# A change to a kernel

A Trainium2 kernel in Tile. Each change is traced through the code before it is run; then its result is given, and at the end why.

## The inputs

From the reference program:

~~~python
D_MODEL = 1024
BATCH = 1
SEQ = 1024
DEPTH = 1
N_MEM = 256
D_MIX = D_MODEL
ML_HEADS = 4
ML_DH = D_MIX // 2 // ML_HEADS
ML_W = ML_HEADS * ML_DH
ML_CHUNK = 64
CONV_W = 4
FX_HEADS = 8
FX_DH = (D_MIX - ML_W) // FX_HEADS
FX_W = FX_HEADS * FX_DH
Q_BLOCK = 128
X_HEADS = 4
X_DH = D_MODEL // X_HEADS
D_FF = 4 * D_MODEL
EPS = 1e-6
IN_SIZES = (2 * ML_W, ML_W, ML_W, ML_HEADS, ML_HEADS, FX_W, FX_W, FX_W, FX_HEADS)
IN_COLS = 4 * ML_W + 2 * ML_HEADS + 3 * FX_W + FX_HEADS
kernel_name = "hymba_mlstm_fox_hybrid"
_drawn_inputs = setup_inputs
def setup_inputs(seed: int = 0) -> dict:
    key = jax.random.key(seed)
    ks = jax.random.split(key, 24)
    f32 = jnp.float32
    def w(k, shape, fan_in):
        return jax.random.normal(k, shape, f32) * (fan_in ** -0.5)
    def gain(k, shape):
        return 1.0 + 0.1 * jax.random.normal(k, shape, f32)
    def small(k, shape):
        return 0.01 * jax.random.normal(k, shape, f32)
    return {
        "x": jax.random.normal(ks[0], (BATCH, SEQ, D_MODEL), f32),
        "mem": jax.random.normal(ks[1], (BATCH, N_MEM, D_MODEL), f32),
        "ln1": gain(ks[2], (DEPTH, D_MODEL)),
        "w_in": w(ks[3], (DEPTH, D_MODEL, IN_COLS), D_MODEL),
        "ml_conv_w": w(ks[4], (DEPTH, CONV_W, 2 * ML_W), CONV_W),
        "ml_conv_b": small(ks[5], (DEPTH, 2 * ML_W)),
        "ml_b_i": small(ks[6], (DEPTH, ML_HEADS)),
        "ml_b_f": 3.0 + 0.1 * jax.random.normal(ks[7], (DEPTH, ML_HEADS), f32),
        "ml_norm": gain(ks[8], (DEPTH, ML_W)),
        "fx_b_f": 3.0 + 0.1 * jax.random.normal(ks[9], (DEPTH, FX_HEADS), f32),
        "w_out": w(ks[10], (DEPTH, D_MIX, D_MODEL), D_MIX),
        "ln_x": gain(ks[11], (DEPTH, D_MODEL)),
        "ln_mem": gain(ks[12], (DEPTH, D_MODEL)),
        "w_xq": w(ks[13], (DEPTH, D_MODEL, D_MODEL), D_MODEL),
        "w_xkv": w(ks[14], (DEPTH, D_MODEL, 2 * D_MODEL), D_MODEL),
        "w_xo": w(ks[15], (DEPTH, D_MODEL, D_MODEL), D_MODEL),
        "ln2": gain(ks[16], (DEPTH, D_MODEL)),
        "w_ff1": w(ks[17], (DEPTH, D_MODEL, D_FF), D_MODEL),
        "w_ff2": w(ks[18], (DEPTH, D_FF, D_MODEL), D_FF),
        "ln_f": gain(ks[19], (D_MODEL,)),
    }
def setup_inputs(seed=0):
    import zlib
    import numpy as np
    out = dict(_drawn_inputs(seed))
    spreads = {}
    factors = {'ml_conv_b': 8.0,
     'ml_b_i': 64.0,
     'ml_b_f': 30.192,
     'fx_b_f': 31.696,
     'ln_x': 5.23,
     'ln_mem': 3.704}
    for name, (base, spread) in spreads.items():
        noise = np.random.default_rng([zlib.crc32(name.encode()), seed]).standard_normal(out[name].shape)
        drawn = base * np.exp(spread * noise) if base else spread * noise
        out[name] = __import__('jax').numpy.asarray(drawn.astype(out[name].dtype))
    for name, factor in factors.items():
        out[name] = (out[name] * factor).astype(out[name].dtype)
    return out
~~~

## The kernel

This version passes the check below. Parts that the changes do not touch are left out, as marked.

~~~python
from contextlib import ExitStack, contextmanager
import numpy as np
import concourse.bass as bass
import concourse.tile as tile
from concourse import mybir
from concourse._compat import with_exitstack
F32 = mybir.dt.float32
F32R = mybir.dt.float32r
AF = mybir.ActivationFunctionType
ALU = mybir.AluOpType
PSUM = bass.MemoryType.PSUM
DRAM = bass.MemoryType.DRAM
COMPUTE = (mybir.EngineType.PE, mybir.EngineType.Activation, mybir.EngineType.DVE, mybir.EngineType.Pool)
P = 128
T = 1024
TH = 512
D = 1024
KT = D // P
# ... lines 19 to 22 left out
XH = 4
# ... lines 24 to 35 left out
def hybrid_layer(ctx: ExitStack, tc: tile.TileContext, a: dict, out: bass.AP):
    nc = tc.nc
    v, s, g = nc.vector, nc.scalar, nc.gpsimd
    pool = ctx.enter_context(tc.tile_pool(name="sb", bufs=1))
    psum = ctx.enter_context(tc.tile_pool(name="ps", bufs=1, space=PSUM))
    dram = ctx.enter_context(tc.tile_pool(name="dr", bufs=1, space=DRAM))
    count = [0]
    def name(tag):
        count[0] += 1
        return f"{tag}_{count[0]}"
    def sb(tag, shape, bufs, dt=F32):
        return pool.tile(shape, dt, tag=tag, name=name(tag), bufs=bufs)
    def act(dt=F32R):
        return sb("act", [P, 8, TH], 7, dt)
# ... lines 50 to 53 left out
    def w4(shape=(P, 1024), dt=F32):
        t = sb("w4", [P, 1024], 5, dt)[: shape[0]]
        return t.rearrange("p (a b) -> p a b", b=shape[2]) if len(shape) == 3 else t
    def z4():
        return sb("z4", [P, T + 3], 2)
    def w2(tag, n=512, dt=F32, p=P):
        return sb("r_" + tag, [P, 512], BUFS[tag], dt)[:p, :n]
    def col(tag, n=1, bufs=3):
        return sb("c_" + tag, [P, 8], bufs)[:, :n]
# ... lines 63 to 79 left out
    load = nc.sync.dma_start
# ... lines 81 to 120 left out
    def rotate(*tags):
        spare[tags] = spare.get(tags, -1) + 1
        return w2(tags[spare[tags] % len(tags)])
# ... lines 124 to 126 left out
    def weight_load(src, n=1024):
        raw = sb("wr", [P, 1024], 2)[:, :n]
        last_raw[:] = [load(raw, src)]
        return raw
    def weight_parts(raw):
        n = raw.shape[1]
        hi = sb("wh", [P, 1024], 3, F32R)[:, :n]
        lo = sb("wl", [P, 1024], 3, F32R)[:, :n]
# ... lines 135 to 168 left out
    def square_sum(acc, x, first, by=s, add=v, tag="c"):
        sq = acc if first else w2(tag)[:, : x.shape[-1]]
# ... lines 171 to 184 left out
    def to_row(dst, cols, n, at, bank=None):
# ... lines 186 to 193 left out
    def proj(w, x, tiles, kn=KT, order=None, into=None):
# ... lines 195 to 201 left out
    at = 0
# ... lines 203 to 205 left out
    kxd = dram.tile([XH, P, 2, 2, NM], F32, name="kxd")
    vxd = dram.tile([XH, P, 2, 2, NM], F32, name="vxd")
# ... lines 208 to 210 left out
    def mem_prepare():
        acc = w2("b")
        for i in range(KT // 2):
            if i == 2:
                yield
            raw = w2("f")
            load(raw.rearrange("p (k c) -> p k c", k=2), a["mem"][:, 2 * i : 2 * i + 2])
            square_sum(acc, raw, i == 0)
            hi = w2("p", dt=F32R)
# ... lines 220 to 244 left out
    raws = [sb("wr", [P, 1024], 2) for _ in range(2)]
    wg_raw = z4()[:, : KT * 16].rearrange("p (k c) -> p k c", k=KT)
    for k in range(KT):
        if k % 2 == 0:
            c = slice(k % 4 * 256, k % 4 * 256 + 512)
            load(raws[k // 4][:, c], a["w_mv"][0, k // 4, :, c])
# ... lines 251 to 258 left out
    ws = [(sb("wh", [P, 1024], 3, F32R), sb("wl", [P, 1024], 3, F32R)) for _ in range(2)] + [(w4(dt=F32R), z4()[:, :1024].bitcast(F32R))]
    ws = [both(w, lambda z: z[:, : n * WV].rearrange("p (k c) -> p k c", k=n)) for w, n in zip(ws, (3, 3, 2))]
    tiles = [[ps_tile(t)[:, :WV] for t in ts] for ts in (("mm", "tp", "m2", "tp"), ("sc", "sc", "sc"))]
    def cut_x(hf, k, n=1):
# ... lines 263 to 269 left out
    def cut_w(k):
        w = both(ws[k // 3], lambda z: z[:, k % 3, :256])
        split(*w, raws[k // 4][:, k % 4 * 256 : k % 4 * 256 + 256])
# ... lines 273 to 275 left out
    wide = [w4() for _ in range(3)]
# ... lines 277 to 281 left out
    small = w4()
# ... lines 283 to 346 left out
    on = w4((GW, T))
# ... lines 348 to 355 left out
        for hf in range(2):
# ... lines 357 to 360 left out
        for hf in range(2):
# ... lines 362 to 365 left out
        for hf in range(2):
# ... lines 367 to 377 left out
    def gate_cols():
# ... lines 379 to 383 left out
        cut = (w4(dt=F32R)[:GW], w4(dt=F32R)[:GW])
# ... lines 385 to 400 left out
    def conv_silu(n, hi, lo):
        w = weights(a["w_in"][n])
        z = z4()
        g.memset(z[:, 0:3], 0.0)
        for _, hf, ps in proj(w, h, 1):
            v.tensor_tensor(out=z[:, 3 + hf * TH : 3 + hf * TH + TH], in0=ps, in1=row[:, hf * TH : hf * TH + TH], op=ALU.mult)
        y = z4()[:, :T]
# ... lines 408 to 416 left out
    def carried(hd, y):
# ... lines 418 to 420 left out
        kw = w2("b")
# ... lines 422 to 426 left out
        kh, kl = w2("d", dt=F32R), w2("e", dt=F32R)
# ... lines 428 to 432 left out
        c32 = w2("c", P)
        s.activation(c32, ps[:, P : 2 * P], AF.Copy)
        v.tensor_tensor(out=c32, in0=ps[:, 0:P], in1=c32, op=ALU.add)
        c2 = w2("p", 2 * P, F32R)
# ... lines 437 to 441 left out
    def carry(hd, q, y, m1, c, n_):
        e = w2("c")
# ... lines 444 to 447 left out
        num, den = w2("f"), w2("b")
# ... lines 449 to 453 left out
    def ml_head(hd, q, k, og, num1, den1):
# ... lines 455 to 458 left out
        for hf in range(2):
            nmb = w2("a")
            load(nmb, rows[hd : hd + 1, hf * TH : hf * TH + TH].broadcast_to([P, TH]))
            num = ov_()
            acc = den1 if hf else w2("b")
            last = 4 * hf + 3
            for j in range(4 * hf, last + 1):
# ... lines 466 to 470 left out
                wt = acc if j == 0 else w2("c")
# ... lines 472 to 475 left out
                wh, wl = w2("d", dt=F32R), w2("e", dt=F32R)
# ... lines 477 to 481 left out
            sq = w2("c")
# ... lines 483 to 486 left out
            else:
                nsb = w2("f")
# ... lines 489 to 504 left out
        for hf in range(2):
            fb = w2("a")
# ... lines 507 to 515 left out
            yh, yl = w2("y", dt=F32R), y.bitcast(F32R)
# ... lines 517 to 520 left out
    def fx_project(which, n):
        w = weights(a["w_in"][12 + 4 * which + n])
        for _, hf, ps in proj(w, h, 1):
            lo = w2("p")
            v.scalar_tensor_tensor(out=lo, in0=ps, scalar=1.0 if which else FXD ** -0.5, in1=row[:, hf * TH : hf * TH + TH], op0=ALU.mult, op1=ALU.mult)
            hi = w2("p", dt=F32R)
# ... lines 527 to 535 left out
    def ml_project(hd):
        qk = quarters(F32R) if hd % 2 else [w4(dt=F32R) for _ in range(4)]
# ... lines 538 to 547 left out
        og = w4()
        for _, hf, ps in proj(weights(a["w_in"][8 + hd]), h, 1):
# ... lines 550 to 560 left out
    for hd in range(MLH):
# ... lines 562 to 566 left out
    for _ in range(2):
# ... lines 568 to 582 left out
    def fx_step():
        if coming:
            dst, src = coming.pop(0)
            load(dst.bitcast(F32), src)
    masks = []
    def mask():
        while masks:
            nc.tensor.matmul(masks.pop(0), identb, causal, start=False, stop=True)
# ... lines 591 to 626 left out
    class Values:
# ... lines 628 to 636 left out
        def cut(self):
            c = slice(self.d0 * P, TH)
            cut_turn[0] += 1
            if cut_turn[0] % 3:
                self.p = w2("d", dt=F32R), w2("e", dt=F32R)
            else:
                t = w4(dt=F32R)
# ... lines 644 to 654 left out
    def fx_close(hd, hf, ov):
        if hd % 2 == 0:
            om[hf] = w2("f")
        rng = slice(hd % 2 * FXD, hd % 2 * FXD + FXD)
        t = w2("c")
        s.activation(t[0:FXD], ov[FXD:], AF.Copy)
        v.tensor_tensor(out=om[hf][rng], in0=ov[0:FXD], in1=t[0:FXD], op=ALU.add)
    def fx_store(hd, hf):
        hi, lo = w2("y", dt=F32R), om[hf].bitcast(F32R)
# ... lines 664 to 667 left out
    def score_parts():
        for hd in range(FXH):
            for hf in range(2):
# ... lines 671 to 673 left out
                else:
                    t = [w4((P, 2, TH)) for _ in range(2)]
# ... lines 676 to 682 left out
    def fv_load(hd):
        t = w4((P, 8, P), F32R)
# ... lines 685 to 688 left out
        for hd in range(FXH):
# ... lines 690 to 697 left out
    x1d = dram.tile([2, P, KT, TH], F32, name="x1d")
    def mix_load(k0, k1, hf):
        t = act().rearrange("p (e k) c -> p e k c", e=2)
        for p_ in range(2):
            load(t[:, p_, : k1 - k0].bitcast(F32), mix[hf, p_, :, k0:k1])
        return [(t[:, 0, k], t[:, 1, k]) for k in range(k1 - k0)]
    def mix_tile(k, hf):
        t = z4()[:, :T].bitcast(F32R).rearrange("p (e c) -> p e c", e=2)
        for p_ in range(2):
# ... lines 707 to 750 left out
    def out_unit(hf, n):
# ... lines 752 to 761 left out
        def sink(x, ps):
            v.tensor_tensor(out=x, in0=ps, in1=x, op=ALU.add)
            load(x1d[hf, :, n], x)
        return [a["w_out_a"][n]], run
    units = []
    for n in range(XH):
        units += [key_unit(2 * n), value_unit(n), key_unit(2 * n + 1)]
    units += [out_unit(hf, n) for hf in range(2) for n in range(KT)]
    sources = [(u, src) for u, (srcs, _) in enumerate(units) for src in srcs]
    raws_, cuts_, halves = [], {}, [0]
    def raw_load():
        n = len(raws_)
        if n < len(sources):
            src = sources[n][1]
            raw = sb("wr", [P, 1024], 2)[:, : src.shape[-1]]
            last_raw[:] = [load(raw, src)]
            raws_.append(raw)
    def cut_half():
# ... lines 780 to 782 left out
        if e == 0:
            cuts_.setdefault(sources[n][0], []).append(tuple(sb(t, [P, 1024], 3, F32R)[:, :c] for t in ("wh", "wl")))
# ... lines 785 to 796 left out
    def filler():
        for u, (srcs, run) in enumerate(units):
            now[0] = u
            cut_for(u)
            yield from run(cuts_.pop(u))
# ... lines 802 to 806 left out
    def slot(values, until):
        with in_order():
# ... lines 809 to 811 left out
            while ended:
                fx_close(*ended[0])
                hd, hf, _ = ended.pop(0)
# ... lines 815 to 820 left out
            while adds and not closing and len(adds) >= (LAG if x else 1):
                y = adds.pop(0)
# ... lines 823 to 837 left out
            while exped:
                exped.pop(0).scale()
# ... lines 840 to 848 left out
            elif stores:
                fx_store(*stores.pop(0)[:2])
# ... lines 851 to 859 left out
            if until and n < len(sources) and (e or sum(u >= now[0] for u, _ in sources[:n]) < 3):
# ... lines 861 to 885 left out
    for step in fill:
        n, e = divmod(halves[0], 2)
        if n < len(sources) and (e or sum(u >= now[0] for u, _ in sources[:n]) < 3):
# ... lines 889 to 895 left out
    for hf in range(2):
        hi, lo = act(), act()
        acc = w2("b")
        def full_sink(n, hf, ps):
            t = rotate("p", "d", "e")
            with tc.issue_after(last_raw[0].ins):
                got = load(t, x1d[hf, :, n])
# ... lines 903 to 905 left out
            v.tensor_tensor(out=t, in0=ps, in1=t, op=ALU.add)
            done = load(x1d[hf, :, n], t)
            split(hi[:, n], lo[:, n], t, vec[:, VEC["ln_x"] + n :][:, 0:1])
            square_sum(acc, t, n == 0)
            if hf == 1 and n == KT - 3:
                mix_done.append(done)
            if hf and n == 2:
                rsqrt_sums(acc0, rcol[:, 0:4], 4)
            if hf and n == 4:
                row_second(0)
        def row_second(hf):
            at = slice(hf * TH, hf * TH + TH)
            to_row(row[:, at], rcol[:, 4 * hf : 4 * hf + 4], 4, rowd[2:3, at])
        out_proj(a["w_out_b"], mix_fx[hf], hf, full_sink)
        h2.append((hi, lo))
        acc0 = acc
    def cross_head(hd, hf):
        q = []
        for kk in range(2):
            t = [rotate(*tags).bitcast(F32R) for tags in ((("b",), ("c",)), (("p",), ("a", "y")))[kk]]
            for _, _, ps in proj(weights(a["w_xq"][2 * hd + kk]), h2, 1, order=[(hf, 0)], into=ps_tile(("mm", "m2")[kk])):
                split(*t, ps, 1.0 / 16.0)
            q.append(t)
        kx, vx = w4(dt=F32R), w4(dt=F32R)
        with tc.issue_after(mix_done[0].ins):
            load(kx.bitcast(F32), kxd[hd].rearrange("p e k c -> p (e k c)"))
            load(vx.bitcast(F32), vxd[hd].rearrange("p e m c -> p (e m c)"))
        kx, vx = (t.rearrange("p (e k c) -> p e k c", e=2, k=2) for t in (kx, vx))
        vx_parts = (vx[:, 0], vx[:, 1])
        pts = [(w2("d", dt=F32R), w2("e", dt=F32R)) for _ in range(2)]
        pr = (w4() if hf and hd == XH - 1 else z4()[:, :T]).rearrange("p (i c) -> p i c", i=4)
        den, rden, mxc = col("den", 4), col("rden", 4), col("mx", 4)
        sps = [sc().rearrange("p (i c) -> p i c", i=2) for _ in range(2)]
        for i in range(4):
            sp = sps[i // 2]
            for kk in range(2):
                mm3(sp[:, i % 2], both(q[kk], lambda z: z[:, i * P : (i + 1) * P]), (kx[:, 0, kk], kx[:, 1, kk]), kk == 0, kk == 1)
            if i % 2:
                v.tensor_reduce(out=mxc[:, i - 1 : i + 1], in_=sp, axis=mybir.AxisListType.X, op=ALU.max, negate=True)
                v.tensor_tensor(out=mxc[:, i - 1 : i + 1], in0=mxc[:, i - 1 : i + 1], in1=rcol[:, 4 * hf + i - 1 : 4 * hf + i + 1], op=ALU.mult)
        for i in range(4):
            s.activation(pr[:, i], sps[i // 2][:, i % 2], AF.Exp, bias=mxc[:, i : i + 1], scale=rcol[:, 4 * hf + i : 4 * hf + i + 1], accum_out=den[:, i : i + 1])
        v.reciprocal(rden, den)
        for i in range(4):
            g.tensor_scalar(out=pr[:, i], in0=pr[:, i], scalar1=rden[:, i : i + 1], scalar2=1.0, op0=ALU.mult, op1=ALU.mult)
        yield
        for m in range(2):
            ps = tp()
            for i in range(4):
                nc.tensor.transpose(ps[:, i * P : (i + 1) * P], pr[:, i, m * P : (m + 1) * P], ident)
            split(*pts[m], ps)
        for kk in range(2):
            n = 2 * hd + kk
            ov = ov_()
            for m in range(2):
                mm3(ov, both(vx_parts, lambda z: z[:, m, kk * P : (kk + 1) * P]), pts[m], m == 0, m == 1)
            o_sink(n, hf, ov)
    x2d = dram.tile([P, KT // 2, 2, 2, TH], F32, name="x2d")
    ys, free = [{}, {}], []
    def y_next(n, hf):
        if not free:
            i = len(ys[0]) + len(ys[1])
            if i < 10:
                x = w4()
                free.extend((x[:, :TH], x[:, TH:]))
            else:
                free.append(w2("def"[(i - 10) % 3]))
        ys[hf][n] = free.pop(0)
    NB = 8
    ORDER = ("11", "t1", "t3", "t2", "21", "t4", "22")
    right = [dram.tile([7, P, 2, 2, TH], F32, name=f"right{b}") for b in range(NB - 1)]
    plain = dram.tile([4, P, 2, 2, TH], F32, name="plain")
    cycle = ("sc", "mm", "tp", "sc", "m2", "tp", "sc", "ov")
    def bank():
        turn[0] += 1
        return ps_tile(cycle[turn[0] % 8])
    def sub(out_, x, y, by=v):
        by.tensor_tensor(out=out_, in0=x, in1=y, op=ALU.subtract)
    def h_tile():
        t = act()
# ... lines 986 to 993 stand in the diff
    todo = {2 * b + k: (b, k, 4 * b + k, 4 * b + 2 + k) for b in range(NB) for k in range(2)}
    todo.update({p_ - XP: (0, 0, 2 * p_, 2 * p_ + 1) for p_ in range(XP)})
    cuts = {}
    def left_up(p_, group):
        if group == 0:
            raws[p_] = raw_pair(p_, *todo[p_][2:])
        r1, r2 = raws[p_]
        x11, x12, x21, x22 = r1[:, :TH], r1[:, TH:], r2[:, :TH], r2[:, TH:]
        hi, lo = (sb(t, [P, 1024], 3, F32R) for t in ("wh", "wl"))
        if group < 2:
            split(hi, lo, (r1, r2)[group])
        else:
# ... lines 1006 to 1012 stand in the diff
            s3 = thirds[p_] = w2("e") if p_ > 1 else x11
            sub(s3, x11, x21, by)
            by.tensor_tensor(out=x21, in0=x21, in1=x22, op=ALU.add)
            sub(x22, x22, s3, by)
            sub(x12, x12, x22, by)
        for e in range(2):
            cuts[p_, ((1, 2), (5, 6), (3, 7))[group][e]] = both((hi, lo), lambda t: t[:, e * TH : e * TH + TH].rearrange("p (k c) -> p k c", k=4))
        if group == 2:
            del raws[p_]
    raws, thirds = {}, {}
    RIGHTS = {1: "11", 2: "21", 5: "t1", 6: "t2", 3: "22", 7: "t3", 4: "t4"}
    NP = 2 * NB
    both_of = lambda p_, order=RIGHTS: [(q_, i) for i in order for q_ in (p_, p_ + 1)]
    xo_jobs = [(p_, i) for p_ in (-4, -3) for i in (1, 2, 5)] + both_of(-XP, (6, 3, 7, 4)) + both_of(2 - XP, (1, 2, 5, 6, 7, 4, 3))
    jobs = xo_jobs + both_of(0)
    for p_ in range(2, NP - 1):
        jobs += [(p_, i) for i in (1, 5, 6, 2)] + ([(p_ - 1, 4)] if p_ > 2 else []) + [(p_, 3), (p_, 7)]
    jobs += [(NP - 1, 1), (NP - 1, 6), (NP - 2, 4)] + [(NP - 1, i) for i in (5, 7, 2, 3, 4)]
    GROUP = {1: 0, 2: 0, 5: 1, 6: 1, 7: 2, 3: 2}
    first = {}
    for at, (p_, i) in enumerate(jobs):
        if i in GROUP:
            first.setdefault((p_, GROUP[i]), at)
    prep = sorted(first, key=first.get)
    LEAD = 5
    def prepare(at):
        while prep and first[prep[0]] <= at + LEAD:
            left_up(*prep.pop(0))
    def cut_h(c, hf, ks=range(4)):
        k0 = 4 if c in ("21", "22", "t4") else 0
        for k in ks:
            ins = split(H[c][0][:, k], H[c][1][:, k], ys[hf][k0 + k])
        return ins
    O = {}
    od = {c: dram.tile([4, P, TH], F32, name="od_" + c) for c in ("11", "12", "21", "22", "t1", "t2")}
    def o_cut(c, k, x):
        if k == 0:
            O[c] = h_tile()
        split(O[c][0][:, k], O[c][1][:, k], x)
    def o_sink(n, hf, ov):
        k = n % 4
        o = w2("f")
        s.activation(o, ov, AF.Copy)
        load(od[f"{n // 4 + 1}{hf + 1}"][k], o)
# ... lines 1057 to 1071 stand in the diff
            load(t, od[of][k])
        return c, k, x, y
    def o_late_cut(c, k, x, y):
        sub(x, x, y, g)
        o_cut(c, k, x)
    accs = [w2("b") for _ in range(2)]
    inv = gcol.rearrange("p a b -> p (a b)")[:, :8]
    def norm_factors(hf):
        ps = bank()
        sum_cols(ps[:, 0:4], accs[hf], 4)
        c = slice(4 * hf, 4 * hf + 4)
        v.tensor_scalar(out=inv[:, c], in0=ps[:, 0:4], scalar1=1.0 / D, scalar2=EPS, op0=ALU.mult, op1=ALU.add)
        for _ in range(2):
            v.tensor_tensor(out=inv[:, c], in0=inv[:, c], in1=rcol[:, c], op=ALU.mult)
    summed = [0, 0]
    def x2_done(n, hf):
        t = ys[hf][n]
        load(x2d[:, n // 2, n % 2, hf], t)
        square_sum(accs[hf], t, summed[hf] == 0, add=g if summed[hf] % 2 else v, tag="p")
        summed[hf] += 1
        v.scalar_tensor_tensor(out=t, in0=t, scalar=vec[:, VEC["ln2"] + n : VEC["ln2"] + n + 1], in1=row[:, hf * TH : hf * TH + TH], op0=ALU.mult, op1=ALU.mult)
    xo_banks = ["mm", "m2", "sc", "sc", "sc", "tp", "mm", "m2", "tp", "ov", "sc", "sc"]
    class OutPair:
        def __init__(self, p_):
            self.n = todo[p_][2]
            for n in (self.n, self.n + 1):
                for hf in range(2):
                    y_next(n, hf)
                    load(ys[hf][n], x1d[hf, :, n])
        def run(self, i, l):
            n = self.n
            r = O[RIGHTS[i]]
            at_ = {1: "a", 2: "a", 5: "c", 3: "c", 6: "b", 7: "b", 4: "b"}[i]
            if i in (1, 5, 6):
                setattr(self, at_, ps_tile(xo_banks.pop(0)))
            ps = getattr(self, at_)
            for k in range(4):
                mm3(ps, both(l, lambda t: t[:, k]), both(r, lambda t: t[:, k]), i in (1, 5, 6) and k == 0, k == 3, True)
            if i == 1:
                p1 = w2("p")
                s.activation(p1, ps, AF.Copy)
                for n_, hf in ((n + 1, 1), (n, 1), (n + 1, 0)):
                    g.tensor_tensor(out=ys[hf][n_], in0=p1, in1=ys[hf][n_], op=ALU.add)
                return
            n_, hf = {2: (n, 0), 5: (n + 1, 1), 6: (n, 1), 3: (n, 1), 7: (n + 1, 1), 4: (n + 1, 0)}[i]
            y = ys[hf][n_]
            v.tensor_tensor(out=y, in0=ps, in1=y, op=ALU.add)
            if i not in (5, 6):
                x2_done(n_, hf)
    outs = {}
    def out_job(at):
        prepare(at)
        p_, i = jobs[at]
        if p_ not in outs:
            outs[p_] = OutPair(p_)
        outs[p_].run(i, cuts.pop((p_, i)))
    def second(k):
        sub(ys[0][k], ys[1][4 + k], ys[0][k], g)
        cut_h("t2", 0, (k,))
    def third(k):
        sub(ys[1][k], ys[1][4 + k], ys[1][k], g)
        cut_h("t3", 1, (k,))
    def fourth(k):
        sub(ys[0][4 + k], ys[0][4 + k], ys[0][k], g)
        cut_h("t4", 0, (k,))
# ... lines 1137 to 1142 stand in the diff
                for at in range(LAST):
                    out_job(at)
            for _ in steps:
                pass
            if hf == 0 and hd < 2:
                (row_second(1) if hd else rsqrt_sums(acc0, rcol[:, 4:8], 4))
    order_late = [(c, k) for c in ("t3", "t4") for k in range(4)]
    for at in range(LAST, NX):
        out_job(at)
        if 4 <= at < 12:
            o_late_cut(*o_late(*order_late[at - 4]))
        p_, i = jobs[at]
        if p_ == -1:
            if i == 1:
                H["11"] = h_tile()
                cut_h("11", 0)
            elif i == 2:
                H["t1"] = h_tile()
                for k in range(4):
                    sub(ys[0][k], ys[1][k], ys[0][k], g)
                    cut_h("t1", 0, (k,))
            elif i == 5:
                H["21"] = h_tile()
                cut_h("21", 0, (0, 2))
            elif i == 4:
                cut_h("21", 0, (1, 3))
    H.update({c: h_tile() for c in ("t2", "22", "t3", "t4")})
    rest = [lambda k=k: second(k) for k in range(4)] + [lambda k=k: cut_h("22", 1, (k,)) for k in range(4)] + [lambda k=k: third(k) for k in range(4)] + [lambda k=k: fourth(k) for k in range(4)]
    def squared(x, y):
        s.activation(x, y, AF.Relu)
        s.activation(x, x, AF.Square)
    unused = []
    class Pair:
        def __init__(self, p_):
            self.p_ = p_
            self.u, self.t = {}, {}
        def add(self, out_, ps, x):
            v.tensor_tensor(out=out_, in0=ps, in1=x, op=ALU.add)
        def run(self, i, l):
            r = H[RIGHTS[i]]
            at_ = {1: "a", 2: "a", 5: "c", 3: "c", 6: "b", 7: "b", 4: "b"}[i]
            if i in (1, 5, 6):
                setattr(self, at_, bank())
            ps = getattr(self, at_)
            for k in range(4):
                mm3(ps, both(l, lambda t: t[:, k]), both(r, lambda t: t[:, k]), i in (1, 5, 6) and k == 0, k == 3, True)
            u = self.u
            if i == 1:
                self.p1 = w2("p") if self.p_ > 1 else row[:, TH * (self.p_ % 2) :][:, :TH]
                s.activation(self.p1, ps, AF.Copy)
            elif i == 2:
                u["11"] = rotate("a", "y") if self.p_ > 1 else w2("p")
                squared(u["11"], ps)
            elif i == 5:
                if self.p_ == NP - 1:
                    u["22"] = unused.pop()
                else:
                    t = w4()
                    u["22"], self.t1 = t[:, :TH], t[:, TH:]
                    if self.p_ == NP - 2:
                        unused.append(self.t1)
                self.add(u["22"], ps, self.p1)
            elif i in (6, 3):
                if "12" not in u:
                    u["12"] = w2("f")
                    self.add(u["12"], ps, self.p1)
                else:
                    self.add(u["12"], ps, u["12"])
                    squared(u["12"], u["12"])
            elif i == 7:
                self.add(u["22"], ps, u["22"])
                squared(u["22"], u["22"])
            elif i == 4:
                u["21"] = self.p1
                self.add(u["21"], ps, u["21"])
                squared(u["21"], u["21"])
    def put(dst, x):
        hi = w2("d", dt=F32R)
        split(hi, x.bitcast(F32R), x)
        load(dst[0], hi.bitcast(F32))
        load(dst[1], x)
    def put_right(b, k, pair, last):
        u, t1, t = pair.u, pair.t1, pair.t
        u11, u12, u22 = (u[c] for c in ("11", "12", "22"))
        to = lambda c: [right[b][ORDER.index(c), :, p_, k] for p_ in range(2)]
        def one():
            sub(t1, u12, u11)
            load(to("11")[1], u11)
        def two():
            x = w4()
            t[2], t[4] = x[:, :TH], x[:, TH:]
            sub(t[2], u22, t1)
            sub(u12, u22, u12, g)
            load(to("t1")[1], t1)
        def four():
            sub(t[4], t[2], u["21"])
# ... lines 1239 to 1245 left out
    after = [None]
    def left(src):
        q = sb("wr", [P, 1024], 2)
        after[0] = load(q, src)
        q = q.rearrange("p (q c) -> p q c", q=4)
        q21, q11, q12, q22 = (q[:, i] for i in range(4))
        sums = z4()[:, :1024].rearrange("p (q c) -> p q c", q=4)
# ... lines 1253 to 1255 left out
        hq, lq = (w4(dt=F32R)[:, :768].rearrange("p (q c) -> p q c", q=3) for _ in range(2))
        split(hq, lq, q[:, 1:])
        hs, ls = (sb(t, [P, 1024], 3, F32R).rearrange("p (q c) -> p q c", q=4) for t in ("wh", "wl"))
# ... lines 1259 to 1262 left out
    held = []
    def stretch(n):
        x = x2d[:, n // 2, n % 2].rearrange("p h c -> p (h c)")
        if not held:
            held.append(w4())
            load(held[0], x)
        else:
            t = held.pop()
# ... lines 1271 to 1275 left out
    for at, (p_, i) in enumerate(jobs[NX:]):
        prepare(NX + at)
        for _ in range(2):
            if rest and at:
                rest.pop(0)()
        if at in (3, 6):
# ... lines 1282 to 1284 left out
        if at > 31 and at % 8 in (0, 7) and stretches:
            stretch(stretches[0])
            if at % 8 == 7:
                stretches.pop(0)
        if at == len(jobs) - NX - 3:
            lefts = left(a["w_ff2q"][0, 0])
        for _ in range(2 if len(later) > 5 else 1):
            if later:
                later.pop(0)()
        pair = pairs.setdefault(p_, Pair(p_))
        pair.run(i, cuts.pop((p_, i)))
# ... lines 1296 to 1316 left out
    def split_whole():
        while whole:
            hi, lo = whole.pop(0)
# ... lines 1320 to 1336 left out
        for i, hf in ((0, 1), (1, 0)):
            g.tensor_tensor(out=x[:, i, hf], in0=x[:, i, hf], in1=x[:, 1, 1], op=op)
    for at, (b, m) in enumerate(steps):
# ... lines 1340 to 1355 left out
        held = {}
        for i, of, y, op in ((1, 1, x22, ALU.add), (5, 5, x22, ALU.add), (7, 7, x22, ALU.add), (6, 6, x22, ALU.add), (2, 1, x11, ALU.add), (4, 5, x21, ALU.subtract), (3, 7, x12, ALU.subtract)):
# ... lines 1358 to 1373 left out
    def last_weights(i):
# ... lines 1375 to 1377 left out
        else:
            w[i] = w4(dt=F32R), w4(dt=F32R)
# ... lines 1380 to 1410 left out
    def part(at, hf, c0, c1):
# ... lines 1412 to 1414 left out
        acc = w2("b")
# ... lines 1416 to 1432 left out
    with in_order():
        part(1, 1, 0, 256)
        part(2, 1, 256, TH)
        for _ in ending:
# ... lines 1437 to 1485 left out
~~~

## The check

Each version is built for the chip and then run in the instruction-level simulator with its race detector on. The run must end, and the outputs must be finite and agree with the reference within bounds. A version can fail by a data race, a semaphore race, a deadlock, NaN or inf, wrong values, a read of memory that it has not written, or a refusal by the build. The simulator fills memory that was never written with NaN and refuses most reads of bytes that still belong to an earlier tile. Tile gives a tile its slot at its first write; tiles of one tag take their slots in the order in which the code first writes them, while other ready work may be reordered; a deadlock over slots is found when the kernel is built.

## Change 1, to the kernel above

~~~diff
--- before.py
+++ after.py
@@ -986,8 +986,9 @@
         return t[:, 0:4], t[:, 4:8]
     H = {}
     XP = XH
+    halves_of = lambda x: (x[:, :TH], x[:, TH:])
     def raw_pair(p_, n0, n1):
-        raws = [z4()[:, :1024] if p_ % 2 == 0 and p_ >= 0 or p_ % 2 and p_ < 0 else sb("wr", [P, 1024], 2) for _ in range(2)]
+        raws = [sb("wr", [P, 1024], 2) if p_ % 2 else z4()[:, :1024] for _ in range(2)]
         for raw, n in zip(raws, (n0, n1)):
             load(raw, a["w_ff1" if p_ >= 0 else "w_xo"][n])
         return raws
@@ -1006,7 +1007,7 @@
             for c, x in ((slice(0, TH), x12), (slice(TH, 2 * TH), thirds.pop(p_))):
                 split(hi[:, c], lo[:, c], x)
         if group == 0:
-            h22, l22 = (w2(t, dt=F32R) for t in ("bc" if p_ > 1 else "cc" if p_ % 2 else "ay"))
+            h22, l22 = halves_of(w4(dt=F32R)) if p_ == -XP else (w2(t, dt=F32R) for t in ("bc" if p_ > 1 else "cc" if p_ % 2 else "ay"))
             split(h22, l22, x22)
             cuts[p_, 4] = both((h22, l22), lambda t: t.rearrange("p (k c) -> p k c", k=4))
             by = g
@@ -1057,15 +1058,18 @@
         if hf == 0:
             o_cut("21" if n > 3 else "11", k, o)
             return
-        w = w4()
-        old, new = w[:, :TH], w[:, TH:]
-        load(old, od["t1" if n > 3 else "11"][k])
+        if k % 2 == 0:
+            olds[:] = halves_of(w4())
+            for e in range(2):
+                load(olds[e], od["t1" if n > 3 else "11"][k + e])
+        new = olds[k % 2]
         c = "t2" if n > 3 else "t1"
         if n > 3:
             o_cut("22", k, o)
-        sub(new, o, old)
+        sub(new, o, new)
         load(od[c][k], new)
         o_cut(c, k, new)
+    olds = []
     def o_late(c, k):
         x, y = w2("d"), w2("e")
         for t, of in ((x, {"t3": "22", "t4": "21"}[c]), (y, {"t3": "12", "t4": "t2"}[c])):
@@ -1137,6 +1141,8 @@
     NX, LAST = len(xo_jobs), 4
     for hf in range(2):
         for hd in range(XH):
+            if hf and hd == XH - 1:
+                left_up(*prep.pop(0))
             steps = cross_head(hd, hf)
             next(steps)
             if hf and hd == XH - 1:
~~~

### Trace

1. The hunks.
- Hunk 1 adds `halves_of`. It swaps the raw tags for negative `p_` only: -4 and -2 move from "wr" to `z4()`, -3 and -1 from `z4()` to "wr". Both tags have 2 slots.
- Hunk 2: for `p_ == -4`, `h22, l22` become the halves of one `w4` tile (5 slots) instead of `w2("a")` and `w2("y")`.
- Hunk 3: in `o_sink` with `hf == 1`, one `w4` tile serves two values of `k`, both halves are loaded from `od` at even `k`, and `sub` runs in place.
- Hunk 4: one `left_up(*prep.pop(0))` is traced before `cross_head(3, 1)`.

2. What hunk 4 pops. `jobs` 0 to 5 are (-4,1), (-4,2), (-4,5), (-3,1), (-3,2), (-3,5). Jobs 6 to 13 are (-4,6), (-3,6), (-4,3), (-3,3), (-4,7), (-3,7), (-4,4), (-3,4). Job 14 is (-2,1). So `first` is (-4,0):0, (-4,1):2, (-3,0):3, (-3,1):5, (-4,2):8, (-3,2):9, (-2,0):14. The popped entry is (-4, 0). `prepare(0)` then takes the entries with `first <= 5`: (-4,1), (-3,0), (-3,1). `left_up` uses `todo`, `raws`, `cuts` and `thirds`, all defined above the loop, and `raws[-4]` persists until group 2.

3. z4 slots. `raw_pair(-4)` takes both z4 slots, just after head 2's `pr = z4()`, whose readers are head 2's transposes, traced earlier. Does head 3 need a third slot? `pr = (w4() if hf and hd == XH - 1 else z4()...)` gives it a `w4` tile, so it does not. Raws(-4) are last read in group 2, prepared at `at = 3` (8 <= 3 + 5). Raws(-2) take z4 at `at = 9` (14 <= 9 + 5), after that release. Pair 0 takes z4 next, after raws(-2). Jobs 14 to 27 give (-2,2) `first = 22` (i = 7), prepared at `at = 17`, while (0,0) has `first = 28`, prepared at `at = 23`. The release comes six jobs before the request.

4. wr slots. Head 3's `weights(a["w_xq"][...])` are traced before `next(steps)` returns, and raws(-3) follow in `prepare(0)`. Raws(-3) end with group 2 at `at = 4`. Raws(-1) start at `at = 10` (`first = 15`) and end at `at = 18`. Pair 1 has `first = 29`, prepared at `at = 24`. Each pair holds both slots only after the previous pair's last reader.

5. wh and wl, 3 slots each. The sequence is A = cut(-4,0), then Q0 and Q1 for the two `w_xq` blocks, then B = (-4,1), C = (-3,0), D = (-3,1), E = (-4,2). The body of `weights` is left out; `weight_parts` shows one wh and one wl tile per block. A is held until job 1. Q0 and Q1 take the other two slots and are released by the projection. B and C take those two slots. D needs A's release, which needs the matmuls of jobs 0 and 1.
 Can those matmuls sit behind D? D's split is traced in `prepare(0)`, ahead of job 0, and it is first read by job 5. The passing code traced A, B, C, D in the same `prepare(0)`, with D likewise waiting for job 1. More directly, jobs 0 and 1 read only A, `O["11"]` or `O["21"]`, and `ys`. None of these comes from D, and ready work may pass a waiting split. No cycle forms through wh or wl.

6. w4 slots at head 3 of `hf == 1`, in order of first write.
 - h22/l22 of pair -4, new, written in `left_up` and held until job 12, (-4,4).
 - `kx`, released after the score matmuls.
 - `vx`, held until the value matmuls after the `yield`.
 - `pr`, held until the transposes after the `yield`.
 - `OutPair(-4)` at job 0: `y_next` with i = 0 and i = 2 calls `w4()`, giving Y0 and Y1.
 - `OutPair(-3)` at job 3: i = 4 and i = 6 give Y2 and Y3.
 - `olds` in `o_sink(6, 1, ...)`, where k = 2.
 - `OutPair(-2)` at job 14: i = 8 gives Y4.

 The previous `olds`, from head 2 (n = 4, 5), is released by its own store and cut. h22, kx, vx, pr and Y0 fill the five slots. Y1 takes kx's slot. Y2 and Y3 need the slots of `vx` and `pr`.

7. Do `pr` and `vx` come free without Y2 and Y3? The transposes need `pr` and a `tp()` tile. Jobs 0 to 3 pop banks only for i in (1, 5, 6): "mm" at job 0, "m2" at job 2, "sc" at job 3. "tp" and "ov" come later in `xo_banks`. `pts` are tags "d" and "e", and `ov_()` is written by matmuls that need only `vx` and `pts`. So both are released and Y2, Y3 get slots. The five slots then hold h22, Y0, Y1, Y2, Y3.

8. Who releases a slot for `olds`? Y0 to Y3 are `ys` tiles for n = 0 to 3, read by `cut_h("11", 0)`, `second`, `third` and others from job 15 on. h22 is read by job 12, `cuts.pop((-4, 4))`, with `r = O[RIGHTS[4]] = O["t4"]`. Follow what `O["t4"]` needs:
 - `o_late("t4", k)` loads `od["21"][k]` and `od["t2"][k]`, for k = 0 to 3 at `at = 8` to 11.
 - `od["t2"][2]` and `od["t2"][3]` are written by `load(od[c][k], new)` in `o_sink(6, 1)` and `o_sink(7, 1)`, with `new = olds[k % 2]`.
 - Job 12 accumulates over `for k in range(4)`, reading `both(l, ...)[:, k]` against `r[:, k]`. So the last read of h22 waits for `O["t4"][:, 2]` and `[:, 3]`, which wait for `olds`.

 `olds` waits for h22's slot and h22's release waits for `olds`.

9. Can a Y tile break the circle? Y0 holds `ys[0][0]` and `ys[1][0]`. `ys[1][0]` is updated by job 6 with `O["t2"]`, whose k = 2, 3 come from `o_cut(c, k, new)` on `olds`. Y1 (n = 1) has `ys[0][1]` updated by job 12. Y2 and Y3 mirror these through jobs 7 and 13. All four depend on `olds`. Could `olds` be written before Y3? Tiles of one tag are first written in the order the code writes them, and Y3's load at job 3 is traced before `for _ in steps` reaches `o_sink`. In the passing code h22 sat in "a" and "y", so four Y tiles left one slot, through which the two `w` tiles passed in turn. That spare slot now belongs to h22. The slot request for `olds` can never be met.

10. Remaining places.
 - For n <= 3, `od["11"][k + 1]` was stored during `hf == 0`.
 - For n = 4, `od["t1"][0]` and `[1]` were stored by head 0 of `hf == 1`. For n = 6, `[2]` and `[3]` were stored by head 1. Both precede the read.
 - Even and odd `k` fall in one head (n = 2·hd + kk), so `olds` matches `k`.
 - `sub(new, o, new)` computes o − old with the output exactly over the second input, on SBUF fp32 operands that all start at partition 0.
 - `halves_of(w4(dt=F32R))` gives [128, 512] each, rearranged to k = 4, c = 128 as before.
 - No tag or buffer count is added, so SBUF use is unchanged.

11. Weighing. Values, operands and the z4, wr and wh/wl rotations close. The w4 count in steps 6 to 9 leaves six tiles wanting five slots, with every holder's release depending on the sixth. This holds on every schedule, because first writes within a tag keep code order. The forecast is a deadlock over w4 slots, found when the kernel is built, before any simulation.

Verdict before the run: it deadlocks (chance of passing: 6 in 100).

### Result

The version deadlocked.

~~~text
DeadlockException: Deadlock detected!
Tile wr_1667_8857 (needed by I-8859, InstDMACopy from kernel.py::993) is waiting for a slot of tag 'wr' of pool 'sb' (bufs=2); all of that tag's slots are held by wr_1613_8543, wr_1666_8856.
Tile w4_1636_8671 (needed by I-8672, InstDMACopy from kernel.py::1064) is waiting for a slot of tag 'w4' of pool 'sb' (bufs=5); all of that tag's slots are held by w4_1586_8411, w4_1621_8563, w4_1622_8566, w4_1628_8623, w4_1629_8626.
Tile wh_1639_8696 (needed by I-8698, InstActivation from kernel.py::97) is waiting for a slot of tag 'wh' of pool 'sb' (bufs=3); all of that tag's slots are held by wh_1611_8539, wh_1619_8559, wh_1626_8617.
Tile r_f_1689_8991 (needed by I-8992, InstDMACopy from kernel.py::1104) is waiting for a slot of tag 'r_f' of pool 'sb' (bufs=2); all of that tag's slots are held by r_f_1635_8668, r_f_1638_8687.
Tile z4_1709_9166 (needed by I-9168, InstDMACopy from kernel.py::993) is waiting for a slot of tag 'z4' of pool 'sb' (bufs=2); all of that tag's slots are held by z4_1657_8815, z4_1658_8816.
Tile act_1695_9017 (needed by I-9018, InstActivation from kernel.py::97) is waiting for a slot of tag 'act' of pool 'sb' (bufs=7); all of that tag's slots are held by act_1387_7387, act_1453_7724, act_1515_8048, act_1578_8379, act_1579_8384, act_1644_8725, act_1656_8812.
Tile r_d_1685_8969 (needed by I-8970, InstDMACopy from kernel.py::1104) is waiting for a slot of tag 'r_d' of pool 'sb' (bufs=2); all of that tag's slots are held by r_d_1673_8890, r_d_1676_8915.
If the tiles on a line above must be live at the same time, raise bufs= for their tag or give some of them another tag.
  line 1487, in kernel: with tile.TileContext(nc, schedule_with_timeline_sim=True) as tc:
~~~

## Trying a fix

Steps 6 to 9 found it: `w4_1636`, the `olds` load at line 1064, waits behind h22 `w4_1586` and the Y tiles `w4_1621`, `1622`, `1628`, `1629`. The last `olds` needs other storage: hunk 2 left "a" and "y" idle there.

~~~diff
--- before.py
+++ after.py
@@ -1060,5 +1060,5 @@
             return
         if k % 2 == 0:
-            olds[:] = halves_of(w4())
+            olds[:] = (w2("a"), w2("y")) if n == 6 else halves_of(w4())
             for e in range(2):
                 load(olds[e], od["t1" if n > 3 else "11"][k + e])
~~~

Head 3's `q` holds one of "a" and "y" only until its score matmuls, so `olds` gets both, and its stores and cuts release them before pair -2 takes "ay" at `at = 9`. The w4 tag then carries h22 and Y0 to Y3; Y4 follows job 12's release. No tag or byte is added. The remaining risk is a second fault in the moved wr, z4 or wh rotations, behind left-out bodies; a pass is likely. Chance of passing: 85 in 100.

The patched version passed the check.

The pass confirms that moving the last `olds` to "a" and "y" closes the wait over "w4"; the patched version was not run on a chip. For the check, the patch cures the fault and keeps the hunks, giving up only hunk 3's single `w4` tile at `n == 6`. Pair -2's `h22, l22` are written to the same two tags after that `olds`; `BUFS` is left out, so whether they must wait for it, and how many slots the patch's argument has to work with, is not shown. The hunks were tested together, so none is proven alone.

## Why change 1 failed

Tiles of one tag are first written in code order, which is the check's rule, so a request that finds every slot held is met only if some holder can be released without it. Before the change, `h22, l22` of pair -4 sat in "a" and "y". The four `ys` tiles therefore left a fifth "w4" slot for the tiles of `o_sink`.

On a chip. The build stops while the instructions are being ordered, so no program exists and nothing reaches a chip.

The trace in hindsight. Steps 8 and 9 decided it: every holder listed in step 7 depends on `olds`, and the message's "w4" line names five holders and, at line 1064, the waiting `olds`; that the holders depend on it is read from the code.

Step 5 is false in "jobs 0 and 1 read only A, `O["11"]` or `O["21"]`, and `ys`": job 1 calls `x2_done`, which also reads `row` and `vec`. Neither comes from D, so the conclusion stands.

Step 5 rested on the left-out body of `weights`, step 7 on the left-out `tp()` and `ov_()`. The failing version stopped in the build, so the value checks of step 10 were not run on it; they were run on the patched version, whose outputs agreed with the reference within bounds. No second fault showed.

To carry over. When a change moves a long-lived tile into a shared tag, list that tag's tiles in the order of first write and count the holders at each later request. If they fill `bufs`, follow each holder's last reader back to see whether it needs the waiting tile.
